# A change to a kernel

A Trainium2 kernel in raw Bass. Each change is traced through the code before it is run; then its result is given, and at the end why.

## The inputs

From the reference program:

~~~python
D_MODEL = 1024
BATCH = 1
SEQ = 128
DEPTH = 2
DEC_BATCH = 1
DEC_SEQ = 128
PAST_LEN = 128
GRID_W = 64
N_EVEN = (DEPTH + 1) // 2
N_ODD = DEPTH // 2
POOL_WINDOWS = (2, 4, 8, 16)
POOL_GROUPS = 4
POOL_GROUP_DIM = D_MODEL // 8
POOL_DIM = POOL_GROUPS * POOL_GROUP_DIM
HEAD_DIM = 64
N_Q_HEADS = (D_MODEL // 2) // HEAD_DIM
N_KV_HEADS = 2
Q_PER_KV = N_Q_HEADS // N_KV_HEADS
Q_DIM = N_Q_HEADS * HEAD_DIM
KV_DIM = N_KV_HEADS * HEAD_DIM
ATTN_WINDOW = 128
ATTN_BLOCK = 128
ATTN_SCALE = HEAD_DIM ** -0.5
ROPE_BASE = 10000.0
ROPE_AXIS_DIM = HEAD_DIM // 2
IN_AB = POOL_DIM + Q_DIM + 2 * KV_DIM
MIX_AB = POOL_DIM + Q_DIM
CONV_DIM = D_MODEL
CONV_WIDTH = 31
N_GROUPS = 4
EXPERTS_PER_GROUP = 4
N_EXPERTS = N_GROUPS * EXPERTS_PER_GROUP
TOP_K_IN_GROUP = 2
EXPERT_HIDDEN = D_MODEL // 2
EPS = 1e-6
NEG_BIG = -1e30
kernel_name = "hybrid_pool_swa_conformer_hmoe_dit_step"
~~~

The reference program's inputs, by name, type and shape:

~~~text
x_prompt: float32 [1, 128, 1024]
x_sample: float32 [1, 128, 1024]
cache_k: float32 [1, 1, 128, 2, 64]
cache_v: float32 [1, 1, 128, 2, 64]
c: float32 [1, 1024]
c_ctx: float32 [1024]
w_ada: float32 [2, 1024, 6144]
b_ada: float32 [2, 6144]
norm_mix_g: float32 [2, 1024]
norm_ffn_g: float32 [2, 1024]
w_in_ab: float32 [1, 1024, 1280]
pool_w: float32 [1, 4, 128, 128]
pool_scale: float32 [1, 512]
attn_sink: float32 [1, 8]
w_out_ab: float32 [1, 1024, 1024]
conv_w1: float32 [1, 1024, 2048]
conv_b1: float32 [1, 2048]
conv_dw: float32 [1, 31, 1024]
conv_dw_b: float32 [1, 1024]
conv_ln_g: float32 [1, 1024]
conv_ln_b: float32 [1, 1024]
conv_w2: float32 [1, 1024, 1024]
conv_b2: float32 [1, 1024]
router_grp: float32 [2, 1024, 4]
router_exp: float32 [2, 4, 1024, 4]
moe_w1: float32 [2, 16, 1024, 512]
moe_w3: float32 [2, 16, 1024, 512]
moe_w2: float32 [2, 16, 512, 1024]
final_g: float32 [1024]
~~~

## The kernel

This version passes the check below. Parts that the changes do not touch are left out, as marked.

~~~python
from contextlib import ExitStack
# ... lines 2 to 7 stand in the diff
F32 = mybir.dt.float32
AX = mybir.AxisListType
D = 1024
DC = D // P
TG = 128
NT = 2 * TG
HD = 64
NH = 8
NE = 16
FF = 512
FC = FF // P
# ... lines 19 to 27 left out
TAP_CHUNKS = 4
QUAD = 4
QUADS = (TAPS + 1) // QUAD
# ... lines 31 to 33 left out
def last_taps():
    done, count = [0] * TAP_CHUNKS, 0
    for n in range(2 * TAPS + STAGGER):
        if n < 2 * TAPS:
            count += 1
            done[2 * (n // TAPS)] = count
        if n >= STAGGER:
            count += 1
            done[2 * ((n - STAGGER) // TAPS) + 1] = count
    return done
# ... lines 44 to 55 stand in the diff
def ada_keys(l, *parts):
    return [("ada", l, 2 * p + h) for p in parts for h in range(2)]
# ... lines 58 to 77 left out
def place_tiles():
    slots = []
    for n, key in enumerate(STREAM):
# ... lines 81 to 88 left out
        else:
            slots.append(SLOTS - back % (SLOTS + 1))
    turns = [slots[:n + 1].count(s) for n, s in enumerate(slots)]
    before = [max((m for m in range(n) if slots[m] == s), default=None) for n, s in enumerate(slots)]
    before[slots.index(SPARE)] = TILE["out", 0, 0]
    return slots, turns, before
SLOT, TURN, BEFORE = place_tiles()
# ... lines 96 to 102 stand in the diff
        def sem(name):
            return ctx.enter_context(nc.semaphore(name))
        ps = ctx.enter_context(nc.psum_tensor("ps", [P, 8, 512], F32))
        psx = ps[:, 0:4, :].rearrange("p b (h t) -> p (b h) t", h=2)
# ... lines 107 to 113 left out
        cst = sb("cst", [P, C_W])
        ones = sb("ones", [P, P])
        xtok = sb("xtok", [P, 2, D])
        xT = sb("xT", [P, DC, NT])
        hT = sb("hT", [P, DC, NT])
        sq = sb("sq", [P, DC, NT])
# ... lines 120 to 156 left out
        work = sb("work", [P, 6144])
# ... lines 158 to 168 left out
        ushift = [flat[:, a:a + quad].rearrange("p (b g t) -> p b g t", b=4, g=2)
                  for flat, a in ((work, at), (work, at + quad), (tail, 0), (heads, 0))]
        conv = work[:, at + 2 * quad:at + 2 * quad + DC * NT].rearrange("p (c t) -> p c t", c=DC)
        block_taps = QUADS * P // QUAD
        qtap = [[flat[:, a + b * block_taps:a + (b + 1) * block_taps].rearrange("p (s q) -> p s q", s=QUADS)
                 for b in range(blocks)] for flat, a, blocks in (
                     (stage, 0, 4), (stage, 4 * block_taps, 4), (tail, quad, 3))]
# ... lines 176 to 182 stand in the diff
        hid = work[:, 18 * P:22 * P]
        hidT = work[:, 22 * P:26 * P].rearrange("p (f j) -> p f j", f=FC)
        ysel = work[:, 26 * P:34 * P]
        hperm = work[:, 6 * P:22 * P].rearrange("p (k t) -> p k t", k=DC)
# ... lines 187 to 192 stand in the diff
        lg = sb("lg", [P, 2, 20])
# ... lines 194 to 200 stand in the diff
        rest = sb("rest", [P, 2, 2])
        over = sb("over", [P, PAIRS])
        path = sb("path", [P, PAIRS], mybir.dt.int32)
        ident = cst[:, C_ID:C_ID + P]
        rot = cst[:, C_ROT:C_ROT + P]
        cos = cst[:, C_COS:C_COS + P]
        sin = cst[:, C_SIN:C_SIN + P]
# ... lines 208 to 213 stand in the diff
        slot_full = [sem(f"slot_full{s}") for s in range(SLOTS + 1)]
        tiles_used = sem("tiles_used")
# ... lines 216 to 228 left out
        s_xt = sem("s_xt")
# ... lines 230 to 242 left out
        ss_done = sem("ss_done")
# ... lines 244 to 283 left out
        y_zeroed = sem("y_zeroed")
        mask_ready = sem("mask_ready")
# ... lines 286 to 292 stand in the diff
        hsel_lo = [sem(f"hsel_lo_{r}") for r in ("round0", "round1", "again")]
# ... lines 294 to 300 left out
        ysel_done = [sem(f"ysel_done_round{r}") for r in range(2)]
        ysel_lo = [sem(f"ysel_lo_round{r}") for r in range(2)]
        ysel_hi = [sem(f"ysel_hi_round{r}") for r in range(2)]
        round_done = [sem(f"round_done{r}") for r in range(2)]
        pick_back = sem("pick_back")
# ... lines 306 to 311 left out
        dense_sil_ready = sem("dense_sil_ready")
# ... lines 313 to 319 stand in the diff
        s_out = sem("s_out")
# ... lines 321 to 328 left out
        def used(eng, key):
            eng.wait_ge(tiles_used, TILE[key] + 1)
        def product(eng, done, kind, l, k):
            if k % 4 < 2:
                eng.wait_ge(done, k // 4 + 1)
# ... lines 334 to 346 left out
        def _(sp):
            def load(key):
# ... lines 349 to 351 left out
                dst = place(n)[:, 0:DC * width].rearrange("p (k n) -> p k n", k=DC)
                if BEFORE[n] is not None:
                    sp.wait_ge(tiles_used, BEFORE[n] + 1)
                sp.dma_start(dst, src.rearrange("(k p) n -> p k n", p=P)).then_inc(slot_full[SLOT[n]], 16)
            for g, x in enumerate((x_prompt, x_sample)):
                sp.dma_start(xtok[:, g, :], x[0]).then_inc(s_x, 16)
# ... lines 358 to 360 left out
            def load_experts(l):
                first = TILE["w1", l, 0]
                def expert_tile(i, t, expert):
                    n = first + SLOTS * i + t
                    dst = place(n).rearrange("p (k n) -> p k n", k=FC if t >= 4 else DC)
                    src = (moe_w1, moe_w3, moe_w2)[t // 2][l, expert].rearrange("(p k) n -> p k n", p=P)
                    sp.dma_start(dst, src).then_inc(slot_full[SLOT[n]], 16)
                for i in range(PAIRS):
                    for t in range(SLOTS):
                        sp.wait_ge(tiles_used, BEFORE[first + SLOTS * i + t] + 1)
# ... lines 371 to 375 left out
            for g, y in enumerate((y_prompt, y_sample)):
                sp.wait_ge(out_ready[g], 2)
                sp.dma_start(y[0], xtok[:, g, :]).then_inc(s_out, 16)
            sp.wait_ge(s_out, 64)
        @block.tensor
        def _(pe):
            def mm(out, lhsT, rhs, start=True, stop=True):
                return nc.tensor.matmul(out, lhsT, rhs, start=start, stop=stop, skip_group_check=True)
            def ada_rows(keys, j):
# ... lines 385 to 392 left out
                last.then_inc(tiles_used, 1)
# ... lines 394 to 403 left out
            def column_sums(dst, src, ready, count, done):
# ... lines 405 to 407 left out
                last.then_inc(done, 1)
            def norm_sum(n, k):
                pe.wait_ge(sq_ready, DC * n + k + 1)
                last = mm(ps_norm, ones[:, :], sq[:, k, :], k == 0, k == DC - 1)
                if k == DC - 1:
                    last.then_inc(ss_done, 1)
# ... lines 414 to 450 left out
            def project(key, out, ready=None):
# ... lines 452 to 458 left out
                last.then_inc(tiles_used, 1)
# ... lines 460 to 470 left out
            last.then_inc(tiles_used, 1)
            pe.wait_ge(s_kv, 48)
            nc.tensor.transpose(ps[:, 4, NT + P:NT + 2 * P], cktok[:, :], ident).then_inc(qkv_done, 1)
# ... lines 474 to 476 left out
            mm(ps[:, 4, 0:P], rot, kT[:, 0, TG:NT]).then_inc(rot_done, 1)
# ... lines 478 to 526 left out
            for n in range(2):
# ... lines 528 to 539 left out
                last.then_inc(tiles_used, 1)
# ... lines 541 to 545 left out
            def gather(which, half):
                for k in range(4 * half, 4 * half + 4):
                    for g in range(2):
# ... lines 549 to 558 stand in the diff
                    if j == 0:
                        pe.wait_ge(hsel_lo[r], n + 1)
                        pe.wait_ge(mod_taken, (6, 9)[l])
                    else:
                        pe.wait_ge(spread_ready[r], n + 1)
# ... lines 564 to 572 stand in the diff
                            last = mm(ps[c, bank, :], hsel[:, k, c], w[u][:, k, :], k == 0, k == DC - 1)
                        if k == 0 and j == 2 and r == 0:
                            pe.wait_ge(hid_done[r], n * 2 + 1)
                            pe.sem_inc(tiles_used, 2)
                    last.then_inc(hid_done[r], 1)
                if ahead:
                    pe.wait_ge(picked[0], n + l + 2)
                    gather(0, 0)
                for f in range(FC):
                    if f == 2 and r == 0:
                        pe.wait_ge(hid_done[r], n * 2 + 2)
                        pe.sem_inc(tiles_used, 2)
                    if f % 2 == 0:
                        pe.wait_ge(hid_ready[r], n * 2 + (f // 2 + 1))
                    last = nc.tensor.transpose(ps[:, 6 + f // 2, (f % 2) * P:(f % 2 + 1) * P],
                                               hid[:, f * P:(f + 1) * P], ident)
                    if f % 2:
# ... lines 590 to 595 stand in the diff
                    if ahead:
                        pe.wait_ge((hsel_lo, hsel_hi)[h][0], n + 2)
                    for f in range(FC):
                        if h == 0 and f % 2 == 0:
                            pe.wait_ge((hidT_lo[r], hidT_hi[r])[f // 2], n + 1)
                        for u in range(2):
# ... lines 602 to 617 stand in the diff
                w1, w3, w2 = experts_of(l, i)
                pe.wait_ge(mod_taken, (6, 9)[l])
                pe.wait_ge(y_zeroed, l + 1)
# ... lines 621 to 627 left out
                mm(ps[:, 4, :], ones[:, :], gate_diag).then_inc(gatebc_done, 1)
                pe.wait_ge(gatebc_ready, n + 1)
                for u in range(2):
# ... lines 631 to 640 left out
                    for f in range(FC):
                        pe.wait_ge(dense_act_ready, n * 2 * FC + (FC * u + f + 1))
                        for m in range(DC):
                            last = mm(psx[:, m, :], w2[u][:, f, m * P:(m + 1) * P], dense_act[:, f, :],
                                      False, True)
                last.then_inc(round_done[1], 1)
            def crowded(l, i):
                n = i + l * PAIRS
                with nc.body(f"pe_crowded_{n}", parent=pe_at[n], valid_engines=[mybir.EngineType.PE]):
                    way = pe.value_load(path[0:1, i:i + 1], min_val=0, max_val=2)
                    with pe.If(way == 1):
                        pe.wait_ge(picked[1], n + 1)
                        gather(1, 0)
# ... lines 654 to 658 left out
                    with pe.Else():
                        beyond(l, i)
                        pe.sem_inc(spread_done[1], 1)
                        pe.sem_inc(gather_done[1], 2)
                        pe.sem_inc(turn_done[1], 2)
                        pe.sem_inc(ysel_done[1], 2)
                        pe.sem_inc(hid_done[1], 2)
                    pe.wait_ge(round_done[1], n + 1)
                    pe.wait_ge(pick_back, n + 1)
# ... lines 668 to 672 left out
            def moe(l, n):
# ... lines 674 to 694 left out
                mm(ps_rank[:, 2, :], ones[:, :], mask[:, 1, :], False, True).then_inc(rank_done, 1)
                pe.wait_ge(htok_ready, 4 * l + 4)
                pe.wait_ge(slot_ready, l + 1)
                pe.wait_ge(picked[0], l * (PAIRS + 1) + 1)
                gather(0, 0)
                gather(0, 1)
                for i in range(PAIRS):
# ... lines 702 to 706 left out
                    pe.sem_inc(spread_done[1], 1)
# ... lines 708 to 710 left out
                    pe.sem_inc(ysel_done[1], 2)
                    pe.sem_inc(hid_done[1], 2)
                    pe.sem_inc(round_done[1], 1)
# ... lines 714 to 721 left out
            for h in range(2):
# ... lines 723 to 737 left out
                pe.sem_inc(tiles_used, 2)
# ... lines 739 to 802 left out
        def _(act):
# ... lines 804 to 827 left out
            def squares(n, start, stop):
                for k in range(start, stop):
                    act.wait_ge(x_ready, DC * n + k + 1)
                    nc.scalar.activation(sq[:, k, :], xT[:, k, :], ACT.Square).then_inc(sq_ready, 1)
            def norm_act(n, shift, meanwhile=None, start=0):
# ... lines 833 to 835 left out
                act.wait_ge(ss_done, n + 1)
                nc.scalar.activation(root[:, :], ps_norm, ACT.Sqrt, bias=eps[:, 0:1],
                                     scale=1.0 / D).then_inc(root_ready, 1)
# ... lines 839 to 850 left out
            def take_part(keys):
# ... lines 852 to 855 left out
                nc.scalar.activation(part[:, n % 2, :], ps_part, ACT.Copy).then_inc(part_ready, 1)
# ... lines 857 to 863 left out
            nc.scalar.activation(apad[:, :, :, APAD:APAD + TG],
                                 psx[:, 0:4, :].rearrange("p c (g t) -> p c g t", g=2), ACT.Copy).then_inc(a_ready, 1)
            act.wait_ge(qkv_done, 1)
            nc.scalar.activation(kvctx[:, :], ps[:, 5, 0:2 * P], ACT.Copy).then_inc(kv_ready, 1)
            act.wait_ge(kv_ready, 1)
            act.dma_start(state_k[0, 0].rearrange("t h d -> t (h d)"), kvctx[:, 0:P]).then_inc(s_out, 16)
            act.dma_start(state_v[0, 0].rearrange("t h d -> t (h d)"), kvctx[:, P:2 * P]).then_inc(s_out, 16)
# ... lines 871 to 886 left out
            for b in (1, 3, 5):
                act.wait_ge(pt_done, b + 1)
                nc.scalar.activation(probsT[:, 4 * b:4 * b + 4, :], ps[:, b, :], ACT.Copy).then_inc(pt_ready, 1)
            act.wait_ge(pv_done, 1)
            nc.scalar.activation(mixT[:, 4:8, :], psx[:, 0:4, :], ACT.Copy).then_inc(mix_ready, 1)
            norm_act(1, (0, 24))
            take_part(ADA_ROOT[0])
            def take_low(which, count):
                act.wait_ge(gather_done[which], 2 * count + 1)
                nc.scalar.activation(hsel[:, 0:4, :], ps[:, 4, :].rearrange("p (k j) -> p k j", k=4),
                                     ACT.Copy).then_inc(hsel_lo[which], 1)
            def compact(l, i, r):
                n = i + l * PAIRS
                act.wait_ge(hid_done[r], n * 2 + 1)
                nc.scalar.activation(sil, ps[:, 6, :], ACT.Silu).then_inc(sil_ready[r], 1)
                if r == 0 and i + 1 < PAIRS:
                    take_low(0, n + 1)
# ... lines 904 to 911 stand in the diff
                for b in range(4):
                    last = nc.scalar.activation(hperm[:, 2 * b:2 * b + 2, :],
                                                ps[:, 4 + b, :].rearrange("p (k t) -> p k t", k=2), ACT.Copy)
# ... lines 915 to 922 left out
            def crowded(l, i):
                n = i + l * PAIRS
                with nc.body(f"act_crowded_{n}", parent=act_at[n], valid_engines=[mybir.EngineType.Activation]):
# ... lines 926 to 931 left out
                    with act.Else():
# ... lines 933 to 936 left out
                        act.sem_inc(ysel_lo[1], 1)
                    act.wait_ge(round_done[1], n + 1)
# ... lines 939 to 944 stand in the diff
                    nc.scalar.activation(htok[:, b // 2, :].rearrange("t (k p) -> t k p", k=DC)[:, :, rows],
                                         ps[:, b, :].rearrange("t (p k) -> t k p", k=DC),
                                         ACT.Copy).then_inc(htok_ready, 1)
# ... lines 948 to 950 left out
                last.then_inc(y_zeroed, 1)
                act.wait_ge(gexp_in, l + 1)
                nc.scalar.activation(rs[:, 2:4, :], rs[:, 0:2, :], ACT.Exp).then_inc(gexp_out, 1)
                nc.scalar.activation(rg[:, 1], rg[:, 0], ACT.Exp).then_inc(gexp_out, 1)
                act.wait_ge(slot_ready, l + 1)
                take_low(0, l * PAIRS)
                for i in range(PAIRS):
# ... lines 958 to 966 left out
                    act.sem_inc(ysel_lo[1], 1)
# ... lines 968 to 1001 left out
            nc.scalar.activation(mean[:, :], ps[:, 0, 0:NT], ACT.Copy, scale=1.0 / D).then_inc(mean_ready, 1)
            load_sqrt()
            for k in range(DC):
                act.wait_ge(cent_ready, k + 1)
                nc.scalar.activation(sq[:, k, :], conv[:, k, :], ACT.Square).then_inc(csq_ready, 1)
            act.wait_ge(var_done, 1)
            nc.scalar.activation(root[:, :], ps[:, 1, 0:NT], ACT.Sqrt, bias=eps[:, 0:1],
                                 scale=1.0 / D).then_inc(croot_ready, 1)
            for k in range(DC):
                act.wait_ge(cn_ready, k + 1)
                nc.scalar.activation(hT[:, k, :], conv[:, k, :], ACT.Silu, bias=vec[:, V_LNB + k:V_LNB + k + 1],
                                     scale=vec[:, V_LNG + k:V_LNG + k + 1]).then_inc(cs_ready, 1)
# ... lines 1014 to 1027 left out
            for b in range(3):
                act.wait_ge(out_t, b + 1)
                nc.scalar.activation(xtok[:, b // 2, (b % 2) * 512:(b % 2 + 1) * 512], ps[:, b, :],
                                     ACT.Copy).then_inc(out_ready[b // 2], 1)
# ... lines 1032 to 1038 left out
        def _(pool):
# ... lines 1040 to 1050 left out
            pool.dma_start(rows_dw[:, :], conv_dw[0, :, 0:D // 2]).then_inc(s_rows_dw, 16)
            whole = QUAD * (QUADS - 1)
            for j in range(QUAD):
                s = QUADS if j < TAPS - whole else QUADS - 1
                pool.dma_start(rows_q[0:s, :, j, :],
                               conv_dw[0, j:j + QUAD * (s - 1) + 1:QUAD, D // 2:D].rearrange(
                                   "s (n c) -> s n c", c=P // QUAD)).then_inc(s_rows_dw, 16)
# ... lines 1058 to 1060 left out
            pool.sem_inc(small_issued, 1)
# ... lines 1062 to 1068 stand in the diff
            src, at = apad, 0
            for n in range(4):
                step = 1 << n
                length = AL - 2 * step + 1
                dst = asum[:, n % 2]
                nc.gpsimd.tensor_tensor(dst[:, n:4, :, 0:length], src[:, n:4, :, 0:length],
                                        src[:, n:4, :, step:step + length], ALU.add).then_inc(s_pool, 1)
                pool.wait_ge(s_pool, 3 * n + 1)
                lo = APAD - WINDOWS[n] // 2
                nc.gpsimd.tensor_tensor(mean4[:, :, :], dst[:, n, :, lo:lo + TG],
                                        icnt[:, n:n + 1, :].to_broadcast([P, 2, TG]), ALU.mult).then_inc(s_pool, 1)
                pool.wait_ge(s_pool, 3 * n + 2)
                last = nc.gpsimd.tensor_tensor(apad[:, n, :, APAD:APAD + TG], mean4[:, :, :],
                                               apad[:, n, :, APAD:APAD + TG], ALU.subtract).then_inc(s_pool, 1)
# ... lines 1083 to 1094 stand in the diff
            V = nc.vector
            def link(ins):
                chain[0] += 1
                ins.then_inc(s_dve, 1)
                dve.wait_ge(s_dve, chain[0])
# ... lines 1100 to 1132 left out
            for k in range(DC):
                dve.wait_ge(s_xt, k // 2 + 1)
                V.tensor_copy(xT[:, k, :], psx[:, k, :]).then_inc(x_ready, 1)
# ... lines 1136 to 1156 left out
            V.tensor_copy(qT, psx[:, 4:8, :]).then_inc(qraw_ready, 1)
# ... lines 1158 to 1171 left out
            V.tensor_tensor(qT[:, :, TG:NT], rt[:, 0:4, :], rt2[:, 0:4, :], ALU.add).then_inc(qk_ready, 1)
# ... lines 1173 to 1182 left out
            V.tensor_scalar(nmax[:, :, :], nmax[:, :, :], -1.0, None, ALU.mult).then_inc(nmax_ready, 1)
            dve.wait_ge(nmax_ready, 1)
            V.tensor_tensor(esink[:, :, :], nmax[:, :, :], sink[:, :].unsqueeze(1).to_broadcast([P, 2, NH]),
                            ALU.add).then_inc(nmax_ready, 1)
# ... lines 1187 to 1213 left out
            def wide(v, n=4):
                return v.unsqueeze(2).to_broadcast([P, 2, n])
            def route(l):
# ... lines 1217 to 1224 left out
                sel = rg[:, 3].unsqueeze(3).to_broadcast([P, 2, 4, 4])
# ... lines 1226 to 1237 left out
                V.tensor_tensor(mask[:, :, :].rearrange("p g (a e) -> p g a e", a=4), sel,
                                rg[:, 11].unsqueeze(2).to_broadcast([P, 2, 4, 4]), ALU.mult).then_inc(mask_ready, 1)
# ... lines 1240 to 1242 left out
                link(V.scalar_tensor_tensor(out=slot[:, :, 0:NE], in0=ps_rank[:, 0:2, :], scalar=1.0,
                                            in1=mask[:, :, :], op0=ALU.add, op1=ALU.mult))
                V.tensor_scalar(slot[:, :, 0:NE], slot[:, :, 0:NE], -1.0, None, ALU.add)
                link(V.tensor_reduce(crowd[:, :], ps_rank[:, 2, :].rearrange("p (i u) -> p i u", u=2), AX.X, ALU.max))
                link(V.tensor_scalar(over[:, :], crowd[:, :], LIMITS[1], None, ALU.is_gt))
# ... lines 1248 to 1254 stand in the diff
                link(V.tensor_tensor(t0, t0, gsum, ALU.mult))
                link(V.reciprocal(t0, t0))
                link(V.tensor_tensor(rs[:, 9], rs[:, 2], t0, ALU.mult))
                link(V.tensor_tensor(rs[:, 10], rs[:, 3], t0, ALU.mult))
# ... lines 1259 to 1299 stand in the diff
                    f = slice(2 * h, 2 * h + 2)
                    V.tensor_tensor(hid[:, h * 2 * P:(h + 1) * 2 * P].rearrange("s (f p) -> s f p", f=2),
# ... lines 1302 to 1314 stand in the diff
                                                   scalar=CAP - 0.5, in1=gate[:, :, 2 * i:2 * i + 2],
                                                   op0=ALU.is_gt, op1=ALU.mult)
                link_rest.then_inc(rest_ready, 1)
                dve.wait_ge(rest_ready, n + 1)
                shape = [P, 2, 2, TG]
                V.tensor_tensor(gate_diag.rearrange("p (u g) t -> p u g t", u=2),
                                ident.unsqueeze(1).unsqueeze(1).to_broadcast(shape),
                                rest[:, :, :].rearrange("p g u -> p u g").unsqueeze(
                                    3).to_broadcast(shape), ALU.mult).then_inc(gdiag_ready, 1)
# ... lines 1324 to 1327 left out
                for u in range(2):
                    for m in range(FC):
                        turn = FC * u + m + 1
                        dve.wait_ge(dense_sil_ready, n * 2 * FC + turn)
                        V.tensor_tensor(dense_sil[:, m, :], dense_sil[:, m, :], gatebc[:, u, :],
                                        ALU.mult).then_inc(gated, 1)
                        dve.wait_ge(gated, n * 2 * FC + turn)
                        V.tensor_tensor(dense_act[:, m, :], dense_sil[:, m, :], ps[:, 4 + m, NT:2 * NT],
                                        ALU.mult).then_inc(dense_act_ready, 1)
            def crowded(l, i):
                n = i + l * PAIRS
# ... lines 1339 to 1346 stand in the diff
                        dve.sem_inc(gdiag_ready, 1)
                        dve.sem_inc(gatebc_ready, 1)
                        dve.sem_inc(dense_act_ready, 2 * FC)
                        dve.sem_inc(gated, 2 * FC)
# ... lines 1351 to 1359 stand in the diff
                        dve.sem_inc(hidT_hi[1], 1)
                        dve.sem_inc(ysel_hi[1], 1)
                    dve.wait_ge(round_done[1], n + 1)
                    take_high(2, n)
                    dve.br(f"dve_round_{n}")
            def experts(l):
# ... lines 1366 to 1371 left out
                take_high(0, l * PAIRS)
                for i in range(PAIRS):
                    n = i + l * PAIRS
                    way = dve.value_load(path[0:1, i:i + 1], min_val=0, max_val=2)
                    dve_at[n] = nc.cur_bb
# ... lines 1377 to 1385 stand in the diff
                    dve.sem_inc(hid_ready[1], 2)
                    dve.sem_inc(hidT_hi[1], 1)
                    dve.sem_inc(ysel_hi[1], 1)
# ... lines 1389 to 1393 left out
                    dve.br(f"dve_round_{n}")
# ... lines 1395 to 1401 stand in the diff
            norm_dve(2, lambda k, g: gain[:, 1, 0, k, g:g + 1])
            V.memset(upad[:, :, :, 0:HALF], 0.0)
            link(V.memset(upad[:, :, :, HALF + TG:UL], 0.0))
            def quad_taps(j, a, b):
                shape = [P, QUADS, P // QUAD]
# ... lines 1407 to 1413 left out
            def glu(m):
                dve.wait_ge(sig_ready, m + 1)
                gates = sq[:, m, :].rearrange("p (g t) -> p g t", g=2)
                V.scalar_tensor_tensor(out=upad[:, m, :, HALF:HALF + TG] if m < TAP_CHUNKS else gates,
                                       in0=ps[:, m % 6, 0:NT].rearrange("p (g t) -> p g t", g=2),
                                       scalar=vec[:, V_CB1 + m:V_CB1 + m + 1], in1=gates,
                                       op0=ALU.add, op1=ALU.mult).then_inc(u_ready, 1)
            count = [0]
            upto = [0] * TAP_CHUNKS
            def tap(k, t):
                if t == 0:
                    dve.wait_ge(u_ready, k + 1)
                    V.tensor_scalar(cv[k], upad[:, k, :, 0:TG], dw[:, k, 0:1], vec[:, V_DWB + k:V_DWB + k + 1],
                                    ALU.mult, ALU.add).then_inc(tap_done, 1)
                else:
                    dve.wait_ge(tap_done, upto[k])
                    V.scalar_tensor_tensor(out=cv[k], in0=upad[:, k, :, t:t + TG], scalar=dw[:, k, t:t + 1],
                                           in1=cv[k], op0=ALU.mult, op1=ALU.add).then_inc(tap_done, 1)
# ... lines 1432 to 1449 left out
            for k in range(DC):
                V.tensor_tensor(conv[:, k, :], conv[:, k, :], rstd[:, :], ALU.mult).then_inc(cn_ready, 1)
            take_mod(1, 2, 4)
            residual(3, sq, 1, 2, lambda k: dve.wait_ge(yb_ready, k + 1))
# ... lines 1454 to 1459 left out
            for g in range(2):
                t = slice(g * TG, (g + 1) * TG)
                link(V.reciprocal(rstd[:, t], root[:, t]))
                for k in range(DC):
                    V.scalar_tensor_tensor(out=hT[:, k, t], in0=xT[:, k, t], scalar=vec[:, V_FIN + k:V_FIN + k + 1],
                                           in1=rstd[:, t], op0=ALU.mult, op1=ALU.mult).then_inc(hpre_ready, 1)
            dve.wait_ge(out_t, 4)
            V.tensor_copy(xtok[:, 1, 512:1024], ps[:, 3, :]).then_inc(out_ready[1], 1)
# ... lines 1468 to 1473 left out
def shape_constants():
    t = np.zeros((P, C_W), np.float32)
    t[:, C_ID:C_ID + P] = np.eye(P, dtype=np.float32)
    axis, half = HD // 2, HD // 4
# ... lines 1478 to 1484 left out
    tok = np.arange(TG)
# ... lines 1486 to 1493 left out
    t[:, C_IOTA:C_IOTA + 2 * CAP] = np.arange(2 * CAP, dtype=np.float32)
# ... lines 1495 to 1500 stand in the diff
        t[:, C_CNT + w * P:C_CNT + (w + 1) * P] = (1.0 / count).astype(np.float32)
# ... lines 1502 to 1508 left out
def kernel(**inputs):
# ... lines 1510 to 1512 left out
    arrays, args = {}, []
    for name in INPUTS:
        a = np.ascontiguousarray(inputs[name])
        arrays[f"in_{name}"] = a
# ... lines 1517 to 1522 stand in the diff
    result = run_bass_kernel_spmd(nc, [arrays], core_ids=[0])
    return tuple(result.results[0][f"out_{name}"] for name, _ in OUTPUTS)
~~~

## The check

Each version is built for the chip and then run in the instruction-level simulator with its race detector on. The run must end, and the outputs must be finite and agree with the reference within bounds. A version can fail by a data race, a semaphore race, a deadlock, NaN or inf, wrong values, a read of memory that it has not written, or a refusal by the build. The simulator fills memory that was never written with NaN and refuses most reads of bytes that still belong to an earlier tile.

## Change 1, to the kernel above

~~~diff
--- before.py
+++ after.py
@@ -2,6 +2,7 @@
 import numpy as np
 import concourse.bass as bass
 from concourse import mybir
+from concourse.bass import IndirectOffsetOnAxis
 P = 128
 ALU = mybir.AluOpType
 ACT = mybir.ActivationFunctionType
@@ -44,12 +45,16 @@
 last_tap = last_taps()
 SLOTS = 6
 PAIRS = NE // 2
+SENT = PAIRS - 1
 CAP = 64
 LIMITS = (CAP + 0.5, 2 * CAP + 0.5)
 TW = 512
 C_ID, C_ROT, C_COS, C_SIN, C_CNT, C_SEL, C_IOTA, C_UPPER, C_FIRST, C_QUAD = (
     0, 128, 256, 384, 512, 1024, 1036, 1164, 1292, 1296)
-C_W = 1296 + P // QUAD
+C_TOKEN = 1296 + P // QUAD
+C_W = C_TOKEN + 2
+ROWS = 2 * NT
+NOWHERE = 2 * ROWS
 V_NMIX, V_NFFN, V_FIN, V_CB1, V_DWB, V_LNG, V_LNB, V_CB2, V_PSC, V_CCTX, V_C = (
     0, 16, 32, 40, 56, 64, 72, 80, 88, 92, 100)
 V_ROWS = 108
@@ -96,7 +101,7 @@
 def backbone(nc, x_prompt, x_sample, cache_k, cache_v, c, c_ctx, w_ada, b_ada, norm_mix_g, norm_ffn_g,
              w_in_ab, pool_w, pool_scale, attn_sink, w_out_ab, conv_w1, conv_b1, conv_dw, conv_dw_b,
              conv_ln_g, conv_ln_b, conv_w2, conv_b2, router_grp, router_exp, moe_w1, moe_w3, moe_w2,
-             final_g, shape_consts, y_prompt, y_sample, state_k, state_v):
+             final_g, shape_consts, yrows, y_prompt, y_sample, state_k, state_v):
     with ExitStack() as ctx:
         def sb(name, shape, dt=F32):
             return ctx.enter_context(nc.sbuf_tensor(name, shape, dt))
@@ -176,7 +181,6 @@
         qtap[2].append(stage[:, 8 * block_taps:9 * block_taps].rearrange("p (s q) -> p s q", s=QUADS))
         qtap.append(qtap[0])
         pick = work[:, 0:2 * P].rearrange("p (g j) -> p g j", g=2)
-        pick_gate = work[:, 2 * P:4 * P].rearrange("p (g j) -> p g j", g=2)
         spread = work[:, 4 * P:6 * P]
         hsel = work[:, 6 * P:14 * P].rearrange("p (k j) -> p k j", k=DC)
         sil = work[:, 14 * P:18 * P]
@@ -187,6 +191,8 @@
         gate_diag = work[:, 34 * P:38 * P].rearrange("p (n t) -> p n t", n=4)
         gatebc = work[:, 38 * P:42 * P].rearrange("p (u t) -> p u t", u=2)
         htok = xtok
+        ysum = xtok
+        yadd = sq[:, :, :].rearrange("p k t -> p (k t)").rearrange("p (g d) -> p g d", g=2)
         eps = sb("eps", [P, 1])
         early = sb("early", [P, 1])
         mean4 = sb("mean4", [P, 2, TG])
@@ -194,7 +200,10 @@
         r1 = sb("r1", [P, 2, 16])
         rg = sb("rg", [P, 12, 2, 4])
         rs = sb("rs", [P, 12, 2])
-        gate = sb("gate", [P, 2, NE + 2])
+        send = sb("send", [P, 2, 2, NE])
+        target, gate = send[:, :, 0, :], send[:, :, 1, :]
+        row_gate = sb("row_gate", [P, 1])
+        row_at = [sb(f"row_at{n}", [P, 1], mybir.dt.int32) for n in range(2)]
         slot = sb("slot", [P, 2, NE + 2])
         mask = sb("mask", [P, 2, NE])
         crowd = sb("crowd", [P, PAIRS])
@@ -208,6 +217,7 @@
         sel = cst[:, C_SEL:C_SEL + 2 * ADA_MOST]
         first = cst[:, C_FIRST:C_FIRST + 4]
         quad_id = cst[:, C_QUAD:C_QUAD + P // QUAD]
+        token = cst[:, C_TOKEN:C_TOKEN + 2]
         iota = cst[:, C_IOTA:C_IOTA + 2 * CAP]
         upper = cst[:, C_UPPER:C_UPPER + P]
         icnt = cst[:, C_CNT:C_CNT + 4 * P].rearrange("p (w t) -> p w t", w=4)
@@ -286,7 +296,12 @@
         rank_done = sem("rank_done")
         htok_done = sem("htok_done")
         htok_ready = sem("htok_ready")
-        pick_ready = [sem(f"pick_ready_round{r}") for r in range(2)]
+        gates_ready = sem("gates_ready")
+        s_zero = sem("s_zero")
+        zero_ready = sem("zero_ready")
+        y_sent = sem("y_sent")
+        y_back = [sem(f"y_back{g}") for g in range(2)]
+        y_summed = sem("y_summed")
         spread_done = [sem(f"spread_done_round{r}") for r in range(2)]
         spread_ready = [sem(f"spread_ready_round{r}") for r in range(2)]
         gather_done = [sem(f"gather_done_{r}") for r in ("round0", "round1", "again")]
@@ -313,7 +328,6 @@
         dense_act_ready = sem("dense_act_ready")
         picked = [sem(f"picked_round{r}") for r in range(2)]
         gated = sem("gated")
-        picked_back = sem("picked_back")
         rest_ready = sem("rest_ready")
         out_t = sem("out_t")
         out_ready = [sem(f"out_ready{g}") for g in range(2)]
@@ -549,10 +563,16 @@
                         last = mm(ps[:, 4 + half, (k % 4) * P:(k % 4 + 1) * P],
                                   htok[:, g, k * P:(k + 1) * P], pick[:, g, :], g == 0, g == 1)
                 last.then_inc(gather_done[which], 1)
+            def add_sent(l, g):
+                pe.wait_ge(y_zeroed, l + 1)
+                pe.wait_ge(y_summed, 2 * l + g + 1)
+                for m in range(DC):
+                    mm(psx[:, m, g * TG:(g + 1) * TG], ysum[:, g, m * P:(m + 1) * P], ident, False, True)
             def compact(l, i, r):
                 n = i + l * PAIRS
                 w1, w3, w2 = experts_of(l, i)
                 ahead = r == 0 and i + 1 < PAIRS
+                sent = r == 0 and i < SENT
                 for w, bank, j in ((w1, 6, 0), (w3, 7, 2)):
                     tile_landed(l, i, j)
                     tile_landed(l, i, j + 1)
@@ -564,9 +584,13 @@
                     for k in range(DC):
                         if j == 0 and k == 4:
                             pe.wait_ge(hsel_hi[r], n + 1)
-                            pe.wait_ge(pick_ready[r], n + (l + 1 if r == 0 else 1))
+                            pe.wait_ge(gates_ready, l + 1)
+                            if not sent:
+                                for g in range(2):
+                                    nc.tensor.transpose(ps[:, 7, g * TG:(g + 1) * TG], pick[:, g, :], ident)
                             for g in range(2):
-                                last = nc.tensor.transpose(ps[:, 7, g * TG:(g + 1) * TG], pick_gate[:, g, :], ident)
+                                last = mm(ps[:, 7, NT:NT + 4].rearrange("p (s u) -> p s u", s=2), pick[:, g, :],
+                                          send[:, g, :, 2 * i:2 * i + 2], g == 0, g == 1)
                             last.then_inc(spread_done[r], 1)
                         for u in range(2):
                             c = slice(CAP * u, CAP * u + CAP)
@@ -590,6 +614,8 @@
                         last.then_inc(turn_done[r], 1)
                 if ahead:
                     gather(0, 1)
+                elif r == 0:
+                    add_sent(l, 0)
                 tile_landed(l, i, 4)
                 tile_landed(l, i, 5)
                 for h in range(2):
@@ -602,16 +628,20 @@
                             c = slice(CAP * u, CAP * u + CAP)
                             last = mm(ps[c, 4 + h, :], hidT[:, f, c], w2[u][:, f, h * 512:(h + 1) * 512],
                                       f == 0, f == FC - 1)
-                    last.then_inc(ysel_done[r], 1)
+                    if h == 0 or r == 1:
+                        last.then_inc(ysel_done[r], 1)
+                    else:
+                        last.then_inc(tiles_used, 2)
+                if sent:
+                    return
+                if r == 0:
+                    add_sent(l, 1)
                 pe.wait_ge(y_zeroed, l + 1)
                 pe.wait_ge(ysel_lo[r], n + 1)
                 for m in range(DC):
                     if m == 4:
                         pe.wait_ge(ysel_hi[r], n + 1)
                     last = mm(psx[:, m, :], ysel[:, m * P:(m + 1) * P], spread, False, True)
-                    if m == 0 and r == 0:
-                        pe.wait_ge(ysel_done[r], n * 2 + 2)
-                        pe.sem_inc(tiles_used, 2)
                 last.then_inc(round_done[r], 1)
             def beyond(l, i):
                 n = i + l * PAIRS
@@ -904,8 +934,11 @@
                 act.wait_ge(turn_done[r], n * 2 + 1)
                 nc.scalar.activation(hidT[:, 0:2, :], ps[:, 6, 0:2 * P].rearrange("p (f j) -> p f j", f=2),
                                      ACT.Copy).then_inc(hidT_lo[r], 1)
-                act.wait_ge(ysel_done[r], n * 2 + 1)
-                nc.scalar.activation(ysel[:, 0:512], ps[:, 4, :], ACT.Copy).then_inc(ysel_lo[r], 1)
+                act.wait_ge(ysel_done[r], n * (2 if r else 1) + 1)
+                act.wait_ge(spread_ready[r], n + 1)
+                act.wait_ge(y_sent, 16 * (i + l * SENT))
+                nc.scalar.activation(ysel[:, 0:512], ps[:, 4, :], ACT.Identity,
+                                     scale=row_gate[:, 0:1]).then_inc(ysel_lo[r], 1)
             def beyond(l, i):
                 n = i + l * PAIRS
                 act.wait_ge(hperm_done, n + 1)
@@ -939,6 +972,7 @@
                     take_low(2, n)
                     act.br(f"act_round_{n}")
             def moe_act(l):
+                act.wait_ge(s_zero, 32)
                 for b in range(4):
                     act.wait_ge(htok_done, 4 * l + b + 1)
                     rows = slice((b % 2) * 64, (b % 2 + 1) * 64)
@@ -1062,7 +1096,6 @@
             nc.gpsimd.memset(csil[:, :, :], 0.0).then_inc(s_fill, 1)
             nc.gpsimd.memset(ones[:, :], 1.0)
             nc.gpsimd.memset(eps[:, :], EPS)
-            nc.gpsimd.memset(gate[:, :, :], 0.0)
             nc.gpsimd.memset(slot[:, :, :], -1.0).then_inc(s_fill, 1)
             nc.gpsimd.memset(apad[:, :, :, :], 0.0).then_inc(s_fill, 1)
             pool.wait_ge(a_ready, 1)
@@ -1083,12 +1116,39 @@
                 pool.wait_ge(s_pool, 3 * n + 3)
                 src = dst
             pool.sem_inc(pooled_ready, 1)
-            pool.wait_ge(round_done[0], PAIRS)
+            pool.wait_ge(s_xt, 4)
+            nc.gpsimd.memset(xtok[:, 0, :], 0.0).then_inc(zero_ready, 1)
+            pool.wait_ge(zero_ready, 1)
+            for l in range(2):
+                pool.dma_start(yrows[l].rearrange("(p k) d -> p k d", k=ROWS // P),
+                               xtok[:, 0:1, :].to_broadcast([P, ROWS // P, D])).then_inc(s_zero, 16)
+            pool.wait_ge(s_zero, 32)
+            def send_rows(l):
+                for i in range(SENT):
+                    n = i + l * PAIRS
+                    pool.wait_ge(ysel_lo[0], n + 1)
+                    pool.wait_ge(ysel_hi[0], n + 1)
+                    nc.gpsimd.indirect_dma_start(yrows[l], IndirectOffsetOnAxis(ap=row_at[n % 2][:, 0:1], axis=0),
+                                                 ysel, None, bounds_check=ROWS - 1,
+                                                 oob_is_err=False).then_inc(y_sent, 16)
+            def fetch_rows(l):
+                pool.wait_ge(ss_done, 2 * l + 2)
+                pool.wait_ge(spread_done[0], (l + 1) * PAIRS)
+                pool.wait_ge(y_sent, 16 * SENT * (l + 1))
+                for g in range(2):
+                    for c, dst in enumerate((ysum, yadd)):
+                        a = c * NT + g * TG
+                        pool.dma_start(dst[:, g, :], yrows[l][a:a + TG, :]).then_inc(y_back[g], 16)
+            send_rows(0)
+            fetch_rows(0)
+            pool.wait_ge(round_done[0], 1)
             pool.wait_ge(s_out, 32)
             for u in ushift:
                 nc.gpsimd.memset(u[:, :, :, 0:HALF], 0.0)
                 last = nc.gpsimd.memset(u[:, :, :, HALF + TG - QUAD + 1:QL], 0.0)
             last.then_inc(pads_ready, 1)
+            send_rows(1)
+            fetch_rows(1)
         @block.vector
         def _(dve):
             chain = [0]
@@ -1248,7 +1308,11 @@
                 V.scalar_tensor_tensor(out=path[:, :], in0=crowd[:, :], scalar=LIMITS[0], in1=over[:, :],
                                        op0=ALU.is_gt, op1=ALU.add).then_inc(slot_ready, 1)
                 dve.wait_ge(slot_ready, l + 1)
-                choose_pick(l, 0, 0, (picked[0], l * (PAIRS + 1) + 1))
+                choose(l, 0, 0, (picked[0], l * (PAIRS + 1) + 1))
+                link(V.tensor_tensor(target.rearrange("p g (a e) -> p g a e", a=4), sel,
+                                     rg[:, 9].unsqueeze(2).to_broadcast([P, 2, 4, 4]), ALU.mult))
+                V.scalar_tensor_tensor(out=target, in0=target, scalar=float(NT), in1=wide(token, NE),
+                                       op0=ALU.mult, op1=ALU.add)
                 dve.wait_ge(gexp_out, 2 * l + 2)
                 link(V.tensor_reduce(gsum, rg[:, 1], AX.X, ALU.add))
                 link(V.tensor_tensor(t0, rs[:, 2], rs[:, 3], ALU.add))
@@ -1259,41 +1323,52 @@
                 link(V.tensor_tensor(rg[:, 7], rg[:, 7], wide(rs[:, 9]), ALU.mult))
                 link(V.tensor_tensor(rg[:, 9], rg[:, 9], wide(rs[:, 10]), ALU.mult))
                 link(V.tensor_tensor(rg[:, 10], rg[:, 7], rg[:, 9], ALU.add))
-                link(V.tensor_tensor(gate[:, :, 0:NE].rearrange("p g (a e) -> p g a e", a=4), sel,
-                                     rg[:, 10].unsqueeze(2).to_broadcast([P, 2, 4, 4]), ALU.mult))
-                choose_gate(0, pick_ready[0])
-            def choose_pick(l, i, r, chosen):
+                V.tensor_tensor(gate.rearrange("p g (a e) -> p g a e", a=4), sel,
+                                rg[:, 10].unsqueeze(2).to_broadcast([P, 2, 4, 4]),
+                                ALU.mult).then_inc(gates_ready, 1)
+            def choose(l, i, r, chosen):
                 shape = [P, 2, 2, CAP]
                 e = slice(2 * i, 2 * i + 2)
                 V.tensor_tensor(pick.rearrange("p g (u j) -> p g u j", u=2),
                                 iota[:, r * CAP:(r + 1) * CAP].unsqueeze(1).unsqueeze(1).to_broadcast(shape),
                                 slot[:, :, e].unsqueeze(3).to_broadcast(shape), ALU.is_equal).then_inc(chosen[0], 1)
                 dve.wait_ge(chosen[0], chosen[1])
-            def choose_gate(i, done):
-                shape = [P, 2, 2, CAP]
-                e = slice(2 * i, 2 * i + 2)
-                V.tensor_tensor(pick_gate.rearrange("p g (u j) -> p g u j", u=2),
-                                pick.rearrange("p g (u j) -> p g u j", u=2),
-                                gate[:, :, e].unsqueeze(3).to_broadcast(shape), ALU.mult).then_inc(done, 1)
-            def choose(l, i, r, chosen, done):
-                choose_pick(l, i, r, chosen)
-                choose_gate(i, done)
             def take_high(which, count):
                 dve.wait_ge(gather_done[which], 2 * count + 2)
                 V.tensor_copy(hsel[:, 4:8, :], ps[:, 5, :].rearrange("p (k j) -> p k j", k=4)).then_inc(
                     hsel_hi[which], 1)
+            def sum_sent(l, g):
+                dve.wait_ge(y_back[g], 32 * (l + 1))
+                V.tensor_tensor(ysum[:, g, :], ysum[:, g, :], yadd[:, g, :], ALU.add).then_inc(y_summed, 1)
             def compact(l, i, r):
                 n = i + l * PAIRS
+                sent = r == 0 and i < SENT
                 dve.wait_ge(spread_done[r], n + 1)
-                V.tensor_copy(spread, ps[:, 7, 0:NT]).then_inc(spread_ready[r], 1)
+                dve.wait_ge(ysel_lo[0], n)
+                dve.wait_ge(ysel_hi[0], n)
+                if r == 0:
+                    dve.wait_ge(ysel_lo[1], n + 1)
+                    dve.wait_ge(ysel_hi[1], n + 1)
+                if sent:
+                    if i > 1:
+                        dve.wait_ge(y_sent, 16 * (i - 1 + l * SENT))
+                    else:
+                        dve.wait_ge(y_sent, 16 * l * SENT)
+                    for u in range(2):
+                        j = slice(CAP * u, CAP * u + CAP)
+                        V.tensor_scalar(row_at[n % 2][j, :], ps[j, 7, NT + u:NT + u + 1], float(NOWHERE), None, ALU.add)
+                else:
+                    V.tensor_copy(spread, ps[:, 7, 0:NT])
+                for u in range(2):
+                    j = slice(CAP * u, CAP * u + CAP)
+                    last = V.tensor_copy(row_gate[j, :], ps[j, 7, NT + 2 + u:NT + 3 + u])
+                last.then_inc(spread_ready[r], 1)
                 if r:
-                    dve.wait_ge(pick_ready[1], n + 1)
-                    choose(l, i, 0, (picked_back, n + 1), pick_back)
+                    choose(l, i, 0, (pick_back, n + 1))
                 elif i + 1 < PAIRS:
-                    choose(l, i + 1, 0, (picked[0], l * (PAIRS + 1) + i + 2), pick_ready[0])
+                    choose(l, i + 1, 0, (picked[0], l * (PAIRS + 1) + i + 2))
                 else:
                     dve.sem_inc(picked[0], 1)
-                    dve.sem_inc(pick_ready[0], 1)
                 dve.wait_ge(sil_ready[r], n + 1)
                 dve.wait_ge(hid_done[r], n * 2 + 2)
                 for h in range(2):
@@ -1302,13 +1377,23 @@
                                     sil.rearrange("s (p f) -> s f p", f=FC)[:, f, :],
                                     ps[:, 7, :].rearrange("s (p f) -> s f p", f=FC)[:, f, :],
                                     ALU.mult).then_inc(hid_ready[r], 1)
+                if r == 0 and i == SENT:
+                    sum_sent(l, 0)
                 dve.wait_ge(turn_done[r], n * 2 + 2)
                 V.tensor_copy(hidT[:, 2:4, :], ps[:, 7, 0:2 * P].rearrange("p (f j) -> p f j", f=2)).then_inc(
                     hidT_hi[r], 1)
                 if r == 0 and i + 1 < PAIRS:
                     take_high(0, n + 1)
-                dve.wait_ge(ysel_done[r], n * 2 + 2)
-                V.tensor_copy(ysel[:, 512:1024], ps[:, 5, :]).then_inc(ysel_hi[r], 1)
+                elif r == 0:
+                    sum_sent(l, 1)
+                if r:
+                    dve.wait_ge(ysel_done[1], n * 2 + 2)
+                else:
+                    used(dve, ("w2", l, 2 * i + 1))
+                dve.wait_ge(spread_ready[r], n + 1)
+                dve.wait_ge(y_sent, 16 * (i + l * SENT))
+                V.tensor_scalar(ysel[:, 512:1024], ps[:, 5, :], row_gate[:, 0:1], None,
+                                ALU.mult).then_inc(ysel_hi[r], 1)
             def beyond(l, i):
                 n = i + l * PAIRS
                 link_rest = V.scalar_tensor_tensor(out=rest[:, :, :], in0=slot[:, :, 2 * i:2 * i + 2],
@@ -1339,8 +1424,7 @@
                 with nc.body(f"dve_crowded_{n}", parent=dve_at[n], valid_engines=[mybir.EngineType.DVE]):
                     way = dve.value_load(path[0:1, i:i + 1], min_val=0, max_val=2)
                     with dve.If(way == 1):
-                        dve.wait_ge(pick_ready[0], l * (PAIRS + 1) + i + 1)
-                        choose(l, i, 1, (picked[1], n + 1), pick_ready[1])
+                        choose(l, i, 1, (picked[1], n + 1))
                         take_high(1, n)
                         compact(l, i, 1)
                         dve.sem_inc(rest_ready, 1)
@@ -1351,9 +1435,7 @@
                     with dve.Else():
                         beyond(l, i)
                         dve.sem_inc(picked[1], 1)
-                        dve.sem_inc(picked_back, 1)
                         dve.sem_inc(pick_back, 1)
-                        dve.sem_inc(pick_ready[1], 1)
                         dve.sem_inc(spread_ready[1], 1)
                         dve.sem_inc(hsel_hi[1], 1)
                         dve.sem_inc(hid_ready[1], 2)
@@ -1377,9 +1459,7 @@
                     dve.br_eq(way, 0, on_true=f"dve_fits_{n}", on_false=f"dve_crowded_{n}")
                     nc.switch_bb(f"dve_fits_{n}", parent=dve_at[n])
                     dve.sem_inc(picked[1], 1)
-                    dve.sem_inc(picked_back, 1)
                     dve.sem_inc(pick_back, 1)
-                    dve.sem_inc(pick_ready[1], 1)
                     dve.sem_inc(spread_ready[1], 1)
                     dve.sem_inc(hsel_hi[1], 1)
                     dve.sem_inc(hsel_hi[2], 1)
@@ -1395,7 +1475,7 @@
                     nc.switch_bb(f"dve_round_{n}", parent=dve_at[n])
                     dve.wait_ge(pick_back, n + 1)
                     compact(l, i, 0)
-                dve.wait_ge(round_done[0], (l + 1) * PAIRS)
+                dve.wait_ge(round_done[0], l + 1)
             route(0)
             experts(0)
             residual(2, psx, 0, 5, lambda k: None)
@@ -1495,6 +1575,8 @@
     t[:, C_FIRST:C_FIRST + 4] = (4.0, 3.0, 2.0, 1.0)
     t[:, C_UPPER:C_UPPER + P] = np.triu(np.ones((P, P), np.float32), 1)
     t[:, C_QUAD:C_QUAD + P // QUAD] = np.tile(np.eye(P // QUAD, dtype=np.float32), (QUAD, 1))
+    for g in range(2):
+        t[:, C_TOKEN + g] = g * TG + tok - NOWHERE
     for w, size in enumerate(WINDOWS):
         lo, hi = size // 2, size - size // 2 - 1
         count = np.clip(tok + hi + 1, 0, TG) - np.clip(tok - lo, 0, TG)
@@ -1517,6 +1599,7 @@
         args.append(nc.dram_tensor(f"in_{name}", a.shape, mybir.dt.from_np(a.dtype), kind="ExternalInput").ap())
     arrays["in_shape_consts"] = shape_constants()
     args.append(nc.dram_tensor("in_shape_consts", (P, C_W), F32, kind="ExternalInput").ap())
+    args.append([nc.dram_tensor(f"yrows{l}", (ROWS, D), F32, kind="Internal").ap() for l in range(2)])
     for name, shape in OUTPUTS:
         args.append(nc.dram_tensor(f"out_{name}", shape, F32, kind="ExternalOutput").ap())
     backbone(nc, *args)
~~~

### Trace

1. Hunks in order.
 - Import and constants: `IndirectOffsetOnAxis`, `SENT` = 7, `C_TOKEN` = 1328, `C_W` = 1330, `ROWS` = 512, `NOWHERE` = 1024.
 - Signature: `yrows`, two DRAM tensors of 512 x 1024.
 - Buffers: `pick_gate` goes; `ysum` aliases `xtok`, `yadd` aliases `sq`; `send` holds `target` and `gate`; `row_gate` and two int32 `row_at` come.
 - Semaphores: `pick_ready`, `picked_back` out; seven in.
 - PE: `add_sent`, a small product into bank 7 columns 256 to 259, early return for sent pairs, `tiles_used` on the last w2 matmul.
 - ACT: scaled `ysel` low half, wait on `s_zero`.
 - Pool: zeroing, scatter, fetch.
 - DVE: `choose`, `target`, `row_at`, `row_gate`, `sum_sent`, new waits.
 - Host: token columns and the internal tensors.

2. Index values. `t[:, C_TOKEN + g] = g * TG + tok - NOWHERE`, and `target` is second-choice mask times 256 plus that. It reads `rg[:, 9]` before the line that multiplies it by `rs[:, 10]`, so it is still unweighted. A filled slot yields token - 1024 + 0 or 256; adding 1024 gives a row in 0..511, one per token and choice. An empty slot yields 0 + 1024, above `bounds_check=ROWS - 1`, so it is skipped. No destination repeats, which meets the DMA warning on repeated indices.

3. Layout of the product. The output is `"p (s u) -> p s u"`, so column 256+u is the target and 258+u the gate. DVE reads `NT + u` and `NT + 2 + u` on partitions 64u to 64u+63. These agree. Bank 7 is free then: `hsel_hi[0]` n+1 follows the previous `hidT_hi` on DVE. The w3 matmuls into bank 7 wait `spread_ready`, which the last `row_gate` copy raises.

4. Who writes `send`? Both halves are written in `route`, and `gates_ready` rises on the last write; PE waits `gates_ready` l+1. Linked instructions stand between the target write and that increment. `gate` loses two spare columns and its memset, but the printed readers stop at column 15.

5. Counts. `round_done[0]` now rises once a layer; DVE waits l+1 and Pool 1. `ysel_done[0]` rises once a pair (h == 0), ACT waits n+1. DVE's high half waits `used(dve, ("w2", l, 2 * i + 1))`; the last h == 1 matmul adds 2, completing the pair's six tiles. `pick_back` rises once per pair in all three ways. `picked[0]` gets 1+7+1 = 9 per layer, matching `PAIRS + 1`.

6. Is `ysel` rewritten under a scatter? Both writers wait `y_sent` 16*(i+7l): i=0 needs 0, i=3 needs 48, i=7 needs 112. Each send follows `ysel_lo` and `ysel_hi` of its pair, so sends are serial and no two share the count in flight. `row_at[n % 2]` for i=2 waits 16, the end of pair 0's send; for l=1, i=0 it waits 112. Closed.

7. `row_gate`: its writer waits `ysel_lo[0]`/`ysel_hi[0]` at n, and for round 0 also the round 1 counts at n+1. Its readers wait `spread_ready[r]`. ACT and DVE order is therefore explicit.

8. Zero source. Pool waits `s_xt` 4, the count DVE uses for its last transposed bank, before clearing `xtok[:, 0, :]`. Two DMAs bring `s_zero` to 32, and ACT waits 32 before writing `htok` in the same bytes. Every row of `yrows` is written before a fetch, including rows belonging to pair 7 or to later rounds.

9. Fetch. `ysum` overwrites `htok` after `spread_done[0]` reaches 8(l+1), and all gathers of pair 7 precede that on PE. `yadd` overwrites `sq` after `ss_done` 2l+2, the norm sum before each MoE. The scatters have landed: `y_sent` 112(l+1). The Trainium skill's DMA page says a dependent DMA needs the full completion count; this is that wait. `y_back[g]` receives 32 per layer.

10. Deadlock at pair 7? DVE sums g=0 before its `turn_done` wait; PE issues the transposes, then waits `y_summed` 2l+1. DVE then gives `hidT_hi` and sums g=1 before waiting for w2. PE runs w2 without needing g=1, then waits 2l+2. Pool needs `spread_done` of pair 7 and seven sends. No cycle.

11. `add_sent` computes the transpose of a 128 x 128 `ysum` block into `psx[:, m, g half]` with start False. The layout is the one of `ysel` times `spread`. The banks are seeded with zero and `y_zeroed` is awaited; per the PSUM page a zero seed is safe with the bit set or clear.

12. The early `return` removes PE's waits on `ysel_lo`/`ysel_hi`. Those also protected banks 4 and 5. When the following pair fits, its gather ahead waits `picked[0]`, raised by `choose` after DVE's new waits `ysel_lo[0]`, `ysel_hi[0]` at n. So ACT's read of bank 4 is ordered before the write.

13. When the following pair is crowded, DVE runs `choose(l, i, 1, ...)` first, before those waits, and PE does `pe.wait_ge(picked[1], n + 1)` then `gather(1, 0)` into bank 4. Bank 5 is covered by DVE's own order. Bank 4's reader is ACT's scaled copy of the previous sent pair, and no printed wait ties PE or DVE to it. ACT could start after h == 0 and has the length of the h == 1 products, but that is timing, not order. This is a real gap, met only if some expert beyond a layer's first pair holds more than 64 tokens.

14. How likely is that? There are 256 tokens with two choices over 16 experts, a mean of 32 against `CAP` 64. The code treats the crowded path as an exception in separate blocks. The router values are not printed, so it cannot be settled. The `beyond` path needs over 128 and is rarer; the places of `dense_sil` and `dense_act` are left out.

15. Legality. Identity with a per-partition scale from SBUF is ordinary for ACT; DVE reads one PSUM input each time; Pool touches no PSUM; the scatter is on Pool, as the DMA page requires for indirect. Space grows by well under 1 KiB per partition. A matmul completion increment of 2 is new; the Trainium skill says compute semaphores step by 1, without naming 2 as refused for a matmul.

16. Weighing. On the fitting path every new access closes; the riskiest is the fetch over `htok` and `sq`, closed by `spread_done[0]`, `ss_done` and `y_sent`. The fault found is the bank 4 race in a crowded pair after a sent pair, possible only for crowded routing. The forecast is a pass, with that race as the main alternative.

Verdict before the run: it passes the check (chance of passing: 64 in 100).

### Result

The version failed with a data race.

~~~text
PsumBankConflict: PSUM bank conflict (core 0): PE WRITE(ps) and the earlier Activation READ(ps) both use PSUM bank 4, partitions 0-31, and nothing orders them: the earlier instruction is Activation instruction #317 and engine PE is only synchronized with Activation instructions through #316.
Prior Instruction I-10023 : ACT Activation wait:S[y_sent]>=144 out=[dt.float32@work_set+3328:[[6144, 128], [1, 512]]] in=[dt.float32@ps_set+2048:[[4096, 128], [1, 512]], 0, dt.float32@row_gate_set:[[1, 128], [1, 1]], 0] func=ActivationFunctionType.Identity  update:S[ysel_lo_round0]++1
Current Instruction I-7443 :  PE Matmult wait:S[picked_round1]>=12 out=[dt.float32@ps_set+2048:[[4096, 128], [1, 128]]] in=[dt.float32@work_set:[[6144, 128], [1, 128]], dt.float32@xtok_set:[[2048, 128], [1, 128]]] start_tensor_calc=True stop_tensor_calc=False tile_size=(128, 128) tile_position=(0, 0) 
~~~

## Trying a fix

Step 13 found this fault. `y_sent` 144 marks ACT's copy for n = 10, PE's `picked_round1` 12 means n = 11, both on bank 4. The branch must supply `ysel_lo[0]` and `ysel_hi[0]` at n; before `pe.If` it also covers `beyond`, whose `hperm` blocks fill banks 4 to 7.

~~~diff
--- before.py
+++ after.py
@@ -678,4 +678,6 @@
                 n = i + l * PAIRS
                 with nc.body(f"pe_crowded_{n}", parent=pe_at[n], valid_engines=[mybir.EngineType.PE]):
+                    pe.wait_ge(ysel_lo[0], n)
+                    pe.wait_ge(ysel_hi[0], n)
                     way = pe.value_load(path[0:1, i:i + 1], min_val=0, max_val=2)
                     with pe.If(way == 1):
~~~

The n-th `ysel_lo[0]` increment sits on the very copy that read bank 4, so the gather now starts after it. Both counts belong to the previous pair, whose PE work is already issued, so no cycle arises; the next increments follow these waits. Space is unchanged. The remaining risk is that this run stopped at a crowded pair, so later crowded blocks, the fetch and the `add_sent` sums of the second layer were not yet reached. Chance of passing: 82 in 100.

The patched version passed the check.

The run confirms the patch with the race detector on; the patched version was not run on a chip. The `ysel_lo[0]` wait cures the fault. "must supply" is too strong for `ysel_hi[0]`: on way 1 `picked[1]` already follows DVE's copy of bank 5. The patch gives up starting a crowded block's PE work before the previous pair's two copies. No run tested either wait alone, nor shows that `beyond` was taken; its PE lines are left out, so what the two waits do there is not shown.

## Why change 1 failed

In the kernel before the change, every pair met `pe.wait_ge(ysel_lo[r], n + 1)` before its spread product, and that protected bank 4. In the crowded body DVE runs `choose(l, i, 1, (picked[1], n + 1))` before its new `dve.wait_ge(ysel_lo[0], n)`, so `picked[1]` carries no news of ACT's copy.

The rule comes from the message, and the PSUM page agrees: engines must be ordered per bank and quadrant. On a chip an overlap raises `PSUM_COLLISION`, and the reader mostly gets wrong data. ACT's copy also waits for a scatter, but DVE waits for the same `y_sent` count before it raises `picked[1]`, so that wait alone does not put the copy behind PE's write; no chip run shows an overlap.

The trace in hindsight. Step 13 found the exact fault and called it "a real gap". The error is in steps 14 and 16, which set it aside because crowding "cannot be settled" and forecast a pass. A mean of 32 against `CAP` 64 was taken as evidence of rarity without any bound on the maximum. Routing picks a group first and then two of its four experts, so loads can be skewed. `crowd` takes the larger of two experts, and one crowded pair among the seven later pairs of either layer is enough. The printed code cannot prove that the inputs crowd a pair, but it shows no order on that path, and that deserved the greater weight.

Step 13 also spoke of the h == 1 products as ACT's time in hand. It left out `act.wait_ge(y_sent, 16 * (i + l * SENT))`, which can hold the copy back behind a DMA, past those products. Step 12 is right: the gather ahead is ordered through DVE's waits, and the patched version passes with that path unchanged.

To carry over. When a change drops a wait, by an early return or otherwise, follow each later access to the same PSUM bank down every branch, and check that some wait in front of it, direct or through another engine, is met only after the other engine's earlier access has completed. An unordered pair on a rarely taken branch should weigh by the missing order, not by an average load.
